# A change to a kernel

A Trainium2 kernel in raw Bass. Each change is traced through the code before it is run; then its result is given, and at the end why.

## The inputs

From the reference program:

~~~python
D_MODEL = 1024
BATCH = 1
SEQ = 1024
DEPTH = 2
DEC_BATCH = 8
DEC_SEQ = 1
PAST_LEN = 4096
PAGE_SIZE = 128
N_EVEN = (DEPTH + 1) // 2
N_ODD = DEPTH // 2
N_MEM = 256
NORM_EPS = 1e-6
RW_HD = 64
RW_W = D_MODEL // 2
RW_HEADS = RW_W // RW_HD
LORA_W = 64
LORA_A = 64
LORA_G = 128
RW_COLS = 3 * RW_W + LORA_W + LORA_A + LORA_G
RW_SPLITS = [RW_W, 2 * RW_W, 3 * RW_W, 3 * RW_W + LORA_W, 3 * RW_W + LORA_W + LORA_A]
RW_LN_EPS = RW_HD * 1e-5
LRU_W = D_MODEL // 2
LRU_BLOCKS = 8
LRU_BD = LRU_W // LRU_BLOCKS
CONV_W = 4
LRU_C = 8.0
AB_COLS = RW_COLS + 2 * LRU_W
MIX_W = RW_W + LRU_W
SB_HD = 64
SB_W = D_MODEL
SB_HEADS = SB_W // SB_HD
Q_BLOCK = 128
SB_BIAS_LO = -8.0
SB_BIAS_HI = -5.0
MEM_HEADS = 4
MEM_W = D_MODEL // 2
MEM_HD = MEM_W // MEM_HEADS
D_FF = -(-8 * D_MODEL // (3 * 256)) * 256
kernel_name = "rwkv7_rglru_stickbreak_hybrid_step"
~~~

The reference program's inputs, by name, type and shape:

~~~text
x_prompt: float32 [1, 1024, 1024]
x_sample: float32 [8, 1, 1024]
state_rwkv_wkv: float32 [1, 8, 8, 64, 64]
state_rwkv_shift: float32 [1, 8, 1792]
state_lru_h: float32 [1, 8, 512]
state_lru_conv: float32 [1, 8, 3, 512]
cache_sb_k: float32 [1, 320, 128, 16, 64]
cache_sb_v: float32 [1, 320, 128, 16, 64]
page_table: int32 [8, 32]
cache_mem_k: float32 [2, 8, 256, 4, 128]
cache_mem_v: float32 [2, 8, 256, 4, 128]
mem_prompt: float32 [1, 256, 1024]
g_mix: float32 [2, 1024]
g_mem: float32 [2, 1024]
g_memkv: float32 [2, 1024]
g_ffn: float32 [2, 1024]
wq_mem: float32 [2, 1024, 512]
wk_mem: float32 [2, 1024, 512]
wv_mem: float32 [2, 1024, 512]
wo_mem: float32 [2, 512, 1024]
qn_mem: float32 [2, 128]
kn_mem: float32 [2, 128]
w_ffn_gate: float32 [2, 1024, 2816]
w_ffn_up: float32 [2, 1024, 2816]
w_ffn_down: float32 [2, 2816, 1024]
w_in_ab: float32 [1, 1024, 2816]
mu_shift: float32 [1, 1792]
rw_w0: float32 [1, 512]
rw_w2: float32 [1, 64, 512]
rw_a0: float32 [1, 512]
rw_a2: float32 [1, 64, 512]
rw_g2: float32 [1, 128, 512]
rw_kk: float32 [1, 512]
rw_ka: float32 [1, 512]
rw_rk: float32 [1, 512]
rw_lnx_w: float32 [1, 512]
rw_lnx_b: float32 [1, 512]
lru_conv_w: float32 [1, 4, 512]
lru_conv_b: float32 [1, 512]
lru_wa: float32 [1, 8, 64, 64]
lru_ba: float32 [1, 512]
lru_wx: float32 [1, 8, 64, 64]
lru_bx: float32 [1, 512]
lru_lambda: float32 [1, 512]
w_out_ab: float32 [1, 1024, 1024]
w_qkv_sb: float32 [1, 1024, 3072]
w_out_sb: float32 [1, 1024, 1024]
sb_bias: float32 [1, 16]
~~~

## The kernel

This version passes the check below. Parts that the changes do not touch are left out, as marked.

~~~python
from contextlib import ExitStack, contextmanager
from collections import namedtuple
import numpy as np
import concourse.bass as bass
from concourse import mybir
F32 = mybir.dt.float32
F32R = mybir.dt.float32r
I32 = mybir.dt.int32
BF16 = mybir.dt.bfloat16
ALU = mybir.AluOpType
ACT = mybir.ActivationFunctionType
AX = mybir.AxisListType
ds = bass.DynSlice
P = 128
D = 1024
DT = D // P
T = 1024
TT = T // P
# ... lines 19 to 33 left out
HD = 64
C = 64
NC = T // C
MEM = 256
MH = 4
SBH = 16
PAGES = 32
# ... lines 41 to 109 left out
def load_inputs(nc, g, d, ps):
    NG = 2 * (TT + 1)
    with ExitStack() as mem:
        tok = mem.enter_context(tensor(nc, "tokens", [P, TT + 1, D], F32))
        rows = mem.enter_context(tensor(nc, "param_rows", [P, 2, P], F32))
        st = mem.enter_context(tensor(nc, "state_rows", [24, 3, RW_COLS], F32))
        with phase(nc, ("tok_in", TT + 1), "rows_in", "state_in", "turned", "taken_act", "taken_dve", "copied",
# ... lines 117 to 164 left out
            def _(pe):
                for n in range(NG):
                    t, half = n // 2, n % 2
# ... lines 168 to 227 left out
        last = pe.matmul(ps[:, 3 + c, 0:w], g.ident[0:32 * n, 32 * c:32 * c + 1].to_broadcast([32 * n, P]), room.rms[:, :],
                         start=True, stop=True)
# ... lines 230 to 253 left out
def project(nc, g, ps, tiles, kt, x, takes, gains=None, split=None, reload=None, spill=None, squares=None, early=()):
# ... lines 255 to 337 left out
def kept_in(places, after_spill=None):
    def take(act, s, m, banks):
        dst, scale = places[m]
        if m == after_spill:
            act.wait_ge(s.spilled, 16)
        act.activation(cols3(dst), banks, ACT.Copy, scale=scale).then_inc(s.taken, 1)
# ... lines 344 to 355 left out
def ffn_blocks():
    blocks = []
    for first in range(0, FF_T, HIDDEN):
# ... lines 359 to 373 left out
    kind, f, _ = FFN_BLOCKS[j]
# ... lines 375 to 377 left out
def b_pages(g, b, p):
    at = b * PAGES + p
    return g.pages[0:1, at:at + 1]
def ffn(nc, g, d, ps, layer, N, score=None):
    nb, w = cut(N)
    slots = 6 // nb
    def out_of(q):
        at = (q % slots) * nb
# ... lines 386 to 569 left out
def samples_ahead(nc, g, d, ps, score):
    chunks = [(c, min(512, FF - c)) for c in range(0, FF, 512)]
    blocks = []
# ... lines 573 to 588 left out
    with ExitStack() as mem:
        def sb(name, shape):
            return mem.enter_context(tensor(nc, name, shape))
# ... lines 592 to 605 left out
        with phase(nc, ("w_in", AHEAD), "used", "kept_act", "kept_dve", "turned", "made", "squared", "summed", "rooted",
# ... lines 607 to 614 left out
            def _(sp):
# ... lines 616 to 619 left out
                sp.wait_ge(s.copied, 2)
                sp.dma_start(score.rows, qrow[:, :]).then_inc(s.stored, 16)
                sp.wait_ge(s.stored, 16)
            @block.gpsimd
            def _(pool):
                pool.memset(hs[:, :, :], 0.0).then_inc(s.made, 1)
                pool.memset(hid[:, :, :], 0.0).then_inc(s.made, 1)
                pool.tensor_tensor(pick[:, :], g.ident[:, 0:NS], g.ident[:, 32:32 + NS], ALU.add).then_inc(s.made, 1)
                for n in range(2, LANES):
                    pool.wait_ge(s.made, n + 1)
                    pool.tensor_tensor(pick[:, :], pick[:, :], g.ident[:, 32 * n:32 * n + NS], ALU.add).then_inc(s.made, 1)
            @block.scalar
            def _(act):
                def norm(r):
                    if r:
                        act.wait_ge(s.added, 1)
                    act.activation(sq[:, :, :], X8, ACT.Square).then_inc(s.squared, 1)
                    act.wait_ge(s.summed, r + 1)
                    act.activation(rms[:, :], ps[:, 5, 0:NS], ACT.Sqrt, scale=1.0 / D, bias=g.epsc[:, 0:1]).then_inc(s.rooted, 1)
                norm(0)
                for n in range(0, NG, 2):
# ... lines 641 to 647 left out
                    act.activation(part[:, 0, 0:w], ps[:, 0, 0:w], ACT.Copy).then_inc(s.kept_act, 1)
                for half in range(2):
                    act.wait_ge(s.turned, NG - 1 + half)
                    act.activation(qrow[:, half * 512:(half + 1) * 512], ps[0:NS, 6 + half, :], ACT.Copy, scale=HD ** -0.5).then_inc(s.copied, 1)
            @block.vector
            def _(dve):
                def norm(r, gains):
# ... lines 655 to 657 left out
                    dve.tensor_tensor(sq[:, :, :], X8, rms[:, :].unsqueeze(1).to_broadcast([P, DT, NS]), ALU.mult).then_inc(s.scaled, 1)
# ... lines 659 to 663 left out
                for n in range(1, NG, 2):
# ... lines 665 to 672 left out
                    if n + 1 == turned_after["down"]:
                        dve.wait_ge(s.turned, turned_after["down"])
                        dve.tensor_tensor(X8, ps[:, 4, 0:DT * NS].rearrange("p (k b) -> p k b", b=NS), X8, ALU.add).then_inc(s.added, 1)
                        norm(1, COL["g_mix"] + DT)
            @block.tensor
            def _(pe):
# ... lines 679 to 698 left out
                def turn(n):
# ... lines 700 to 703 left out
                    else:
                        bank = {"gate": 2, "up": 3, "down": 4}[kind]
# ... lines 706 to 750 left out
def store_shift_rows(nc, g, d, ps, big, px):
    with ExitStack() as mem:
        rows = mem.enter_context(tensor(nc, "shift_rows", [16, 5, 512], F32))
        with phase(nc, "turned", "copied", "stored") as (s, block):
# ... lines 755 to 765 left out
            def _(act):
                act.wait_ge(s.turned, 1)
                act.activation(rows[0:9, 0:3, :], ps[0:9, 0:3, :], ACT.Copy).then_inc(s.copied, 1)
                act.activation(rows[0:9, 3, 0:256], ps[0:9, 3, 0:256], ACT.Copy).then_inc(s.copied, 1)
                act.activation(rows[0:11, 4, :], ps[0:11, 4, :], ACT.Copy).then_inc(s.copied, 1)
            @block.sync
            def _(sp):
                flat = rows[:, 0:4, :].rearrange("p a c -> p (a c)")
                sp.wait_ge(s.copied, 3)
                sp.dma_start(d.shift_p[0], flat[0:1, 0:RW_COLS]).then_inc(s.stored, 16)
                sp.dma_start(d.shift_s[0], flat[1:9, 0:RW_COLS]).then_inc(s.stored, 16)
                sp.dma_start(d.lru_conv_p[0, 0], rows[0:3, 4, :]).then_inc(s.stored, 16)
                sp.dma_start(d.lru_conv_s[0, :, 2, :], rows[3:11, 4, :]).then_inc(s.stored, 16)
                sp.wait_ge(s.stored, 64)
def rg_lru(nc, g, d, ps, px, gate):
    par, q = g.par, COL
    with ExitStack() as mem:
# ... lines 783 to 789 left out
        with phase(nc, "cleared", "w_in", "padded", "steps", "lam_x", "gated", "lam_exp", "lam_sum", "lam_log", "conv", "gates_a", "gates_x", "gate_sig",
# ... lines 791 to 796 left out
            def _(sp):
# ... lines 798 to 802 left out
                sp.wait_ge(s.rows, 1)
# ... lines 804 to 807 left out
            def _(dve):
# ... lines 809 to 812 left out
                dve.tensor_scalar(lam[:, 1, :], lam[:, 0, :], 1.0, None, ALU.add).then_inc(s.lam_sum, 1)
# ... lines 814 to 844 left out
                for k in range(LRU_T):
# ... lines 846 to 849 left out
                    dve.tensor_tensor(gr[:, k, T:NT], gr[:, k, T:NT], gi[:, k, T:NT], ALU.add).then_inc(s.scanned, 1)
# ... lines 851 to 855 left out
                dve.tensor_copy(h_rows[:, :], ps[0:9, 6, :]).then_inc(s.rows, 1)
            @block.tensor
            def _(pe):
                pe.wait_ge(s.w_in, 64)
                for k in range(LRU_T):
                    pe.wait_ge(s.conv, k + 1)
                    for o, done in ((0, s.gates_a), (1, s.gates_x)):
# ... lines 863 to 867 left out
                        last.then_inc(done, 1)
# ... lines 869 to 873 left out
            def _(act):
# ... lines 875 to 884 left out
                for k in range(LRU_T):
                    act.activation(xc[:, k, :], gr[:, k, :], ACT.Exp).then_inc(s.decayed, 1)
                    act.wait_ge(s.decayed, k + 1)
                    act.activation(gr[:, k, :], gr[:, k, :], ACT.Tanh, scale=-1.0).then_inc(s.tanhs, 1)
# ... lines 889 to 893 left out
def token_shift(nc, g, d, ps, big, w2a, g2, kept, masks):
    mu = COL["mu_shift"]
    with ExitStack() as mem:
        diff = mem.enter_context(tensor(nc, "diff", [P, 2, T], F32))
        sdiff = mem.enter_context(tensor(nc, "sample_diff", [P, RWC_T, NS], F32))
        with phase(nc, "w_in", "steps", "pool_steps", "shifted", "act_steps") as (s, block):
# ... lines 900 to 906 left out
            def _(dve):
# ... lines 908 to 915 left out
                for n, k in enumerate(order):
                    row = big[:, k, :]
                    link(dve.tensor_tensor(diff[:, n % 2, :], row[:, PAD - 1:PAD - 1 + T], row[:, PAD:PAD + T], ALU.subtract))
                    dve.scalar_tensor_tensor(row[:, PAD:PAD + T], diff[:, n % 2, :], g.par[:, mu + k:mu + k + 1],
                                             row[:, PAD:PAD + T], ALU.mult, ALU.add).then_inc(s.shifted, 1)
            @block.scalar
            def _(act):
                act.wait_ge(s.shifted, 2)
                act.wait_ge(s.steps, 4)
                act.activation(big[:, 13, PAD:PAD + NT], big[:, 13, PAD:PAD + NT], ACT.Sigmoid).then_inc(s.act_steps, 1)
                act.activation(big[0:64, 12, PAD:PAD + NT], big[0:64, 12, PAD:PAD + NT], ACT.Tanh).then_inc(s.act_steps, 1)
            @block.gpsimd
            def _(pool):
# ... lines 929 to 936 left out
                for h in range(2):
                    rows = slice(64 * h, 64 * h + 64)
                    def cut(m, pattern, base, mult, keep_where, shape=None):
                        v = masks[rows, m, :]
# ... lines 941 to 944 left out
                    cut(0, [[1, C]], 0, -1, ALU.is_gt)
                    cut(1, [[1, C]], 0, -1, ALU.is_ge)
                    cut(2, [[-1, C]], 0, 1, ALU.is_gt)
                    for lvl in range(6):
                        b = 1 << lvl
                        n = C // (2 * b)
                        v = masks[rows, 3 + lvl, :].rearrange("p (a b) -> p a b", b=2 * b)
                        link(pool.affine_select(out=v, in_=v, compare_op=ALU.is_ge, fill=0.0, base=0,
                                                pattern=[[-2 * b, n], [0, 2 * b]], channel_multiplier=1))
                        link(pool.affine_select(out=v, in_=v, compare_op=ALU.is_gt, fill=0.0, base=b,
                                                pattern=[[2 * b, n], [0, 2 * b]], channel_multiplier=-1))
                        link(pool.affine_select(out=v, in_=v, compare_op=ALU.is_ge, fill=0.0, base=-b,
                                                pattern=[[0, n], [1, 2 * b]], channel_multiplier=0))
                    v = masks[rows, 9, :].rearrange("p (a b) -> p a b", b=2)
                    link(pool.affine_select(out=v, in_=v, compare_op=ALU.is_equal, fill=0.0, base=-1,
# ... lines 960 to 965 stand in the diff
        def sb(name, shape):
            return mem.enter_context(tensor(nc, name, shape, F32))
        names = ["r", "k", "v", "lw", "cum", "a", "kk", "bonus", "e_cum", "e_neg", "e_prev", "tmp"]
        buf = {n: sb(f"pair_{n}", [P, NT]) for n in names}
        rs, ks, vs, lw, cum, a, kk, bonus, e_cum, e_neg, e_prev, tmp = (buf[n] for n in names)
        col = sb("pair_par", [P, 8])
        w2s, g2s = sb("w2_slice", [P, P]), sb("g2_slice", [P, P])
# ... lines 973 to 980 stand in the diff
        sa = sb("sample_sa", [P, NS])
        s_rows = sb("state_rows_out", [HD, P])
        inv, prod = sb("inverse", [P, T]), sb("level_product", [P, T])
        spare = [g.X[:, :, :].rearrange("p k c -> p (k c)")[:, n * T:(n + 1) * T] for n in range(4)]
# ... lines 985 to 990 stand in the diff
            return x[:, b * 512:(b + 1) * 512].rearrange("p (n c) -> p n c", c=64)
        def bank(b):
            return ps[:, b, :].rearrange("p (n c) -> p n c", c=64)
        def mask(m):
            return masks[:, m, :].unsqueeze(1).to_broadcast([P, 8, C])
        two = (0, 1)
        def blocks(half):
            for t in range(4):
                for cp in two:
                    for hp in two:
                        c = 2 * (4 * half + t) + cp
                        yield (slice(t * P + hp * 64, t * P + hp * 64 + 64), slice(64 * cp, 64 * cp + 64),
                               slice(64 * hp, 64 * hp + 64), slice(c * C, (c + 1) * C), 4 * half + t, hp)
        with phase(nc, "copied", "z_made", "a_made", "sig", "dve", "cummed", "exps", "sq", "ssum", "root",
                   "bon", "bsum", "ready", "turned", "tok_copied", "gram", "gram_taken", "level_t", "p_made",
# ... lines 1006 to 1012 stand in the diff
                sp.dma_start(s8[:, :, :], states[:, ds(i * P, P), :].rearrange("b p k -> p b k")).then_inc(s.s8_in, 16)
                sp.wait_ge(s.s8_done, 1)
                out_s = d.wkv_s[0].rearrange("b h v k -> b (h v) k")
                sp.dma_start(out_s[:, ds(i * P, P), :].rearrange("b p k -> p b k"), s8[:, :, :]).then_inc(s.stored, 16)
                sp.wait_ge(s.rows_c, 1)
                sp.dma_start(d.wkv_p[0, 0, ds(2 * i, 2), :, :].rearrange("h v k -> v h k"),
                             s_rows[:, :].rearrange("v (h k) -> v h k", h=2)).then_inc(s.stored, 16)
                sp.wait_ge(s.stored, 32)
            @block.gpsimd
            def _(pool):
                pool.tensor_copy(w2s[:, :], w2a[:, ds(i * P, P)]).then_inc(s.copied, 1)
# ... lines 1024 to 1030 stand in the diff
                        pool.wait_ge(s.p_taken, 2 * (lvl - 1))
                    for b in two:
                        pool.tensor_tensor(halves(tmp, b), halves(lt, b), mask(3 + lvl), ALU.mult).then_inc(s.level_t, 1)
            @block.vector
            def _(dve):
                link = linker(dve, s.dve)
                w0, a0, c_kk, c_ka, c_rk, lnw, lnb = (col[:, n:n + 1] for n in range(7))
                link(dve.tensor_copy(ks[:, :], big[:, ds(i + RWT, 1), PAD:PAD + NT].rearrange("p a c -> p (a c)")))
                dve.wait_ge(s.copied, 2)
                link(dve.tensor_scalar(col[:, 7:8], c_ka, -1.0, 1.0, ALU.mult, ALU.add))
# ... lines 1041 to 1046 left out
                link(dve.tensor_tensor_scan(cum[:, :], kept[:, :], lw[:, :], 0.0, ALU.mult, ALU.add))
                link(dve.tensor_tensor(e_prev[:, :], cum[:, :], lw[:, :], ALU.subtract))
                dve.sem_inc(s.cummed, 1)
                link(dve.tensor_scalar(bonus[:, :], a[:, :], c_ka, col[:, 7:8], ALU.mult, ALU.add))
                link(dve.tensor_tensor(ks[:, :], ks[:, :], bonus[:, :], ALU.mult))
                dve.wait_ge(s.copied, 3)
# ... lines 1053 to 1057 left out
                dve.sem_inc(s.k_inverted, 1)
                dve.wait_ge(s.bsum, 1)
                dve.wait_ge(s.v_copied, 1)
                link(dve.tensor_tensor(cols3(bonus[:, :]), bank3(ps, 4), cols3(vs[:, :]), ALU.mult))
                dve.wait_ge(s.k_spread, 1)
# ... lines 1063 to 1078 left out
                for n in range(1, 8, 2):
                    dve.wait_ge(s.turned, n + 1)
                    dst = (b_tok, a_tok, k_tok, v_tok)[n // 2]
                    dve.tensor_copy(dst[:, 512:1024], ps[:, n, :]).then_inc(s.tok_copied, 1)
                for n, (dst, m) in enumerate(((lt, 0), (inv, 9), (mak, 0), (mrb, 1), (mrk, 1))):
                    for h in two:
                        dve.wait_ge(s.gram, 2 * n + h + 1)
                        dve.tensor_tensor(tokm(dst)[:, :, h, :], bank((2 * n + h) % 6), mask(m), ALU.mult).then_inc(s.gram_taken, 1)
                dve.wait_ge(s.gram_taken, 10)
                idb = g.ident2[:, :].unsqueeze(1).to_broadcast([P, 8, C])
                for b in two:
                    link(dve.tensor_tensor(halves(inv_t, b), halves(lt, b), mask(3), ALU.mult))
                    link(dve.tensor_tensor(halves(inv_t, b), halves(inv_t, b), idb, ALU.add))
                    link(dve.tensor_tensor(halves(inv, b), halves(inv, b), idb, ALU.add))
                    dve.sem_inc(s.x_taken, 1)
                    dve.sem_inc(s.xt_taken, 1)
                for lvl in range(1, 6):
                    for b in two:
                        dve.wait_ge(s.xt_made, 2 * (lvl - 1) + b + 1)
                        if lvl < 5:
# ... lines 1099 to 1119 stand in the diff
                dve.sem_inc(s.y8, 1)
                dve.wait_ge(s.mean, 1)
                link(dve.scalar_tensor_tensor(cols3(e_cum[:, :]), bank3(ps, 2), -1.0 / HD, cols3(tmp[:, :]), ALU.mult, ALU.add))
                dve.sem_inc(s.cent, 1)
                dve.wait_ge(s.vroot, 1)
                link(dve.reciprocal(e_prev[:, 0:N4], e_prev[:, 0:N4]))
                dve.sem_inc(s.v_inverted, 1)
                dve.wait_ge(s.v_spread, 1)
                link(dve.tensor_tensor(cols4(e_cum[:, :]), cols4(e_cum[:, :]), ps[:, 4:8, 0:N4], ALU.mult))
                link(dve.tensor_scalar(e_cum[:, :], e_cum[:, :], lnw, lnb, ALU.mult, ALU.add))
                link(dve.tensor_tensor(e_cum[:, :], e_cum[:, :], bonus[:, :], ALU.add))
                dve.wait_ge(s.gsum, 1)
                row = big[:, ds(i, 1), PAD:PAD + NT].rearrange("p a (n c) -> p (a n) c", n=3)
                link(dve.tensor_tensor(row, bank3(ps, 0), cols3(e_cum[:, :]), ALU.mult))
            @block.scalar
            def _(act):
                w0, a0 = col[:, 0:1], col[:, 1:2]
                act.activation(vs[:, :], big[:, ds(i + 2 * RWT, 1), PAD:PAD + NT].rearrange("p a c -> p (a c)"), ACT.Copy).then_inc(s.v_copied, 1)
                act.wait_ge(s.copied, 2)
# ... lines 1139 to 1143 left out
                act.activation(tmp[:, :], kk[:, :], ACT.Square).then_inc(s.act_steps, 1)
                act.wait_ge(s.cummed, 1)
                act.activation(e_neg[:, :], cum[:, :], ACT.Exp, scale=-1.0).then_inc(s.exps, 1)
                act.activation(e_prev[:, :], e_prev[:, :], ACT.Exp).then_inc(s.exps, 1)
                act.activation(e_cum[:, :], cum[:, :], ACT.Exp).then_inc(s.exps, 1)
# ... lines 1149 to 1151 left out
                for n in range(0, 8, 2):
                    act.wait_ge(s.turned, n + 1)
                    dst = (b_tok, a_tok, k_tok, v_tok)[n // 2]
                    act.activation(dst[:, 0:512], ps[:, n, :], ACT.Copy).then_inc(s.act_steps, 1)
                for lvl in range(1, 6):
                    for b in two:
                        act.wait_ge(s.p_made, 2 * (lvl - 1) + b + 1)
# ... lines 1159 to 1174 stand in the diff
                act.wait_ge(s.cent, 1)
                act.activation(e_neg[:, :], e_cum[:, :], ACT.Square).then_inc(s.csq, 1)
                act.wait_ge(s.var, 1)
                act.activation(e_prev[:, 0:N4], ps[:, 5, 0:N4], ACT.Sqrt, scale=1.0 / HD, bias=g.epsc[:, 1:2]).then_inc(s.vroot, 1)
            @block.tensor
            def _(pe):
                def head_sums(x, first, done):
                    for n in range(3):
                        last = pe.matmul(ps[:, first + n, 0:N3], g.blockones[:, :], x[:, n * N3:(n + 1) * N3], start=True, stop=True)
                    last.then_inc(done, 1)
                def packed_sums(x, bank_at, done):
# ... lines 1186 to 1188 left out
                    last.then_inc(done, 1)
                def unpack(x, first, done):
                    for n in range(4):
                        rows = masks[:, 10 + 2 * n:12 + 2 * n, :].rearrange("p a c -> p (a c)")
                        last = pe.matmul(ps[:, first + n, 0:N4], rows, x[:, 0:N4], start=True, stop=True)
                    last.then_inc(done, 1)
                def block_row(w, x, first, done):
                    for n in range(3):
                        last = pe.matmul(ps[:, first + n, 0:N3], w, x[:, PAD + n * N3:PAD + (n + 1) * N3], start=True, stop=True)
                    last.then_inc(done, 1)
                pe.wait_ge(s.copied, 1)
                block_row(w2s[0:64, :], big[0:64, 12, :], 0, s.z_made)
                block_row(w2s[64:128, :], big[64:128, 12, :], 3, s.a_made)
                pe.wait_ge(s.act_steps, 1)
# ... lines 1203 to 1207 left out
                pe.wait_ge(s.k_inverted, 1)
                unpack(tmp, 0, s.k_spread)
                pe.wait_ge(s.ready, 4)
                for n in range(8):
                    src = (a, kk, ks, vs)[n // 2]
                    for t in range(4):
                        tt = 4 * (n % 2) + t
# ... lines 1215 to 1217 left out
                for n, (l, r) in enumerate(gram):
                    for h in two:
                        g_at = 2 * n + h
                        hp = slice(64 * h, 64 * h + 64)
                        if g_at < 6:
                            if g_at % 2:
                                pe.wait_ge(s.tok_copied, g_at // 2 + 1)
                            else:
                                pe.wait_ge(s.act_steps, 2 + g_at // 2)
                        else:
                            pe.wait_ge(s.gram_taken, g_at - 5)
                        for c in range(NC):
                            cp, cols = slice(64 * (c % 2), 64 * (c % 2) + 64), slice(c * C, (c + 1) * C)
# ... lines 1231 to 1234 left out
                for lvl in range(1, 6):
                    for b in two:
                        pe.wait_ge(s.level_t, 2 * (lvl - 1) + b + 1)
                        pe.wait_ge(s.x_taken, 2 * (lvl - 1) + b + 1)
                        for at, cp, hp, _, tt, h in blocks(b):
                            m = slice(tt * P + h * 64, tt * P + h * 64 + 64)
                            last = pe.matmul(ps[cp, b, at], tmp[cp, m], inv[cp, m], start=True, stop=True)
                        last.then_inc(s.p_made, 1)
                    for b in two:
                        pe.wait_ge(s.p_taken, 2 * (lvl - 1) + b + 1)
                        pe.wait_ge(s.xt_taken, 2 * (lvl - 1) + b + 1)
                        if lvl < 5:
                            for at, cp, hp, _, tt, h in blocks(b):
                                m = slice(tt * P + h * 64, tt * P + h * 64 + 64)
                                last = pe.matmul(ps[cp, 2 + b, at], inv_t[cp, m], prod[cp, m], start=True, stop=True)
                            last.then_inc(s.x_made, 1)
                        for at, cp, hp, _, tt, h in blocks(b):
                            m = slice(tt * P + h * 64, tt * P + h * 64 + 64)
                            last = pe.matmul(ps[cp, 4 + b, at], prod[cp, m], inv_t[cp, m], start=True, stop=True)
                        last.then_inc(s.xt_made, 1)
                pe.wait_ge(s.xt_taken, 12)
                for cp in two:
                    cpr = slice(64 * cp, 64 * cp + 64)
                    for tt in range(TT):
                        for h in two:
                            hpr = slice(64 * h, 64 * h + 64)
                            m = slice(tt * P + h * 64, tt * P + h * 64 + 64)
# ... lines 1262 to 1277 stand in the diff
                        pe.wait_ge(s.spread_used, n - 1)
# ... lines 1279 to 1315 stand in the diff
                pe.wait_ge(s.rows_c, 1)
                packed_sums(e_neg, 5, s.var)
                pe.wait_ge(s.cent, 1)
                block_row(g2s[:, :], big[:, 13, :], 0, s.gsum)
                pe.wait_ge(s.v_inverted, 1)
                unpack(e_prev, 4, s.v_spread)
def sample_step(dve, link, s, g, ps, s8, t8, p8, sa, vec, vs8, y):
    order = [1, 0, 2, 3, 4]
    def fill(n):
        if n >= 2:
            dve.wait_ge(s.spread_made, n - 1)
        link(dve.tensor_tensor(t8[:, n % 2, :, :], g.ident2[:, :].unsqueeze(1).to_broadcast([P, NS, HD]),
                               vec[:, order[n], :].unsqueeze(2).to_broadcast([P, NS, HD]), ALU.mult))
        dve.sem_inc(s.spread, 1)
    def spread(n):
        dve.wait_ge(s.spread_made, n + 1)
        return ps[:, 6 + n % 2, :].rearrange("p (b k) -> p b k", k=HD)
    fill(0)
    fill(1)
    for n in range(5):
# ... lines 1336 to 1341 left out
        elif n < 4:
            rows = (sa, vs8)[n - 2]
            link(dve.tensor_tensor(p8[:, :, :], x, rows[:, :].unsqueeze(2).to_broadcast([P, NS, HD]), ALU.mult))
            link(dve.tensor_tensor(s8[:, :, :], s8[:, :, :], p8[:, :, :], ALU.add))
        else:
# ... lines 1347 to 1349 left out
            dve.sem_inc(s.y8, 1)
# ... lines 1351 to 1370 left out
def memory_middle(nc, g, d, ps, layer, Q, KA, mt):
    scale = P ** -0.5
    NQ = NS * MH
    qn, gain = COL["qn_mem"] + layer, COL["g_memkv"] + layer * DT
    with ExitStack() as mem:
        def sb(name, shape):
            return mem.enter_context(tensor(nc, name, shape))
# ... lines 1378 to 1384 left out
        qd, prod = sb("q_diag", [P, 2, MH, P]), sb("products", [P, 2, 512])
# ... lines 1386 to 1394 left out
        with phase(nc, ("w_in", 2), "v_in", "squared", "summed", "rooted", "inverted", "spread", "scaled", "m_sums", "m_rms", "m_rstd",
# ... lines 1396 to 1411 left out
            def _(pool):
                pool.wait_ge(s.scaled, 3 * MH)
                pool.wait_ge(s.m_sums, 10)
                for b in range(NS):
                    if b >= 2:
                        pool.wait_ge(s.s_spread, b - 1)
                    pool.tensor_tensor(qd[:, b % 2, :, :], g.ident[:, :].unsqueeze(1).to_broadcast([P, MH, P]),
                                       Q[:, :, T + b:T + b + 1].to_broadcast([P, MH, P]), ALU.mult).then_inc(s.diag, 1)
            @block.scalar
            def _(act):
# ... lines 1422 to 1434 left out
                act.activation(ss[:, 2:4], ss[:, 0:2], ACT.Sqrt, scale=1.0 / D, bias=g.epsc[:, 0:1]).then_inc(s.m_rms, 1)
# ... lines 1436 to 1438 left out
                act.activation(cols3(rms[:, :]), bank3(ps, 0), ACT.Sqrt, scale=1.0 / P, bias=g.epsc[:, 0:1]).then_inc(s.rooted, 1)
# ... lines 1440 to 1446 left out
                act.activation(ss[:, 4:12], ss[:, 4:12], ACT.Sqrt, scale=1.0 / P, bias=g.epsc[:, 0:1]).then_inc(s.k_rms, 1)
                act.wait_ge(s.k_turned, 1)
                for t in range(2):
                    act.activation(kt[:, :, t * P:(t + 1) * P], ps[:, t, :].rearrange("p (h c) -> p h c", h=MH), ACT.Copy).then_inc(s.kt_taken, 1)
                act.wait_ge(s.v_made, 2)
                act.activation(vtok[:, :, :], ps[:, 2:4, :], ACT.Copy).then_inc(s.v_taken, 1)
                def keep_out(u):
                    h, half = u // 4, u % 4 // 2
                    act.wait_ge(s.valued, u + 1)
                    act.activation(Q[:, h, half * 512:(half + 1) * 512], ps[:, 4 + half, :], ACT.Copy).then_inc(s.out, 1)
                for u in range(PAIRS + 3):
# ... lines 1458 to 1468 left out
                    if u == 13:
                        act.wait_ge(s.p_turned, 1)
                        act.activation(pt8[:, :, :], ps[:, 7, MEM:MEM + 2 * NQ].rearrange("p (t n) -> p t n", t=2), ACT.Copy).then_inc(s.p_taken, 1)
                    if u == 15:
                        for r in range(2):
                            act.wait_ge(s.s_valued, r + 1)
                            act.activation(prod[:, r, :], ps[:, 6 + r, :], ACT.Copy).then_inc(s.vals_taken, 1)
                    if 1 <= u <= PAIRS:
# ... lines 1477 to 1479 left out
                        act.activation(pt[:, (u - 1) % 2, :], ps[:, 2 + (u - 1) % 2, :], ACT.Copy).then_inc(s.taken, 1)
# ... lines 1481 to 1483 left out
            def _(dve):
# ... lines 1485 to 1498 left out
                for n in range(3):
                    if n < 2:
                        invert(n + 1)
                    cols = slice(n * N3, (n + 1) * N3)
# ... lines 1503 to 1519 left out
                for u in range(PAIRS + 1):
                    if u < PAIRS:
                        dve.wait_ge(s.scored, u + 1)
                        link(dve.tensor_reduce(stat[:, u % 2, 0:2], score(u), AX.X, ALU.max))
                        dve.tensor_scalar(stat[:, u % 2, 2:4], stat[:, u % 2, 0:2], -scale, None, ALU.mult).then_inc(s.shift, 1)
                    if u:
# ... lines 1526 to 1528 left out
                        dve.tensor_tensor(probs(u - 1), probs(u - 1), st[:, 4:6].unsqueeze(2).to_broadcast([P, 2, MEM]), ALU.mult).then_inc(s.normed, 1)
                    if u < NS:
                        score_sample(u)
                    if u == 10:
                        dve.wait_ge(s.z_turned, 1)
                        link(dve.tensor_reduce(stat8[:, 0:1], ps[0:NQ, 7, 0:MEM], AX.X, ALU.max))
                        dve.tensor_scalar(stat8[:, 1:2], stat8[:, 0:1], -scale, None, ALU.mult).then_inc(s.z_shift, 1)
# ... lines 1536 to 1542 left out
            def _(pe):
# ... lines 1544 to 1550 left out
                def memory_rows(n, t, done):
                    for k in range(DT):
                        last = pe.matmul(ps[:, 2 * n + t, :], mg[:, k, t * P:(t + 1) * P], W[n][:, k, :], start=k == 0, stop=k == DT - 1)
                    last.then_inc(done, 1)
# ... lines 1555 to 1611 left out
                def values(u):
                    h, at = u // 4, u % 4
# ... lines 1614 to 1616 left out
                    elif at % 2 == 0:
                        pe.wait_ge(s.out, 2 * (h - 1) + at // 2 + 1)
# ... lines 1619 to 1678 left out
def sb_values(nc, g, d, ps, H, V):
    QC, KP, SLOTS = 256, 2, 3
    NQ, NK = D // QC, DT // KP
    with ExitStack() as mem:
# ... lines 1683 to 1685 left out
        rows = raw[:, :, :, :].rearrange("p s k c -> p (s k) c")[96:P, 0:NQ, :]
# ... lines 1687 to 1691 left out
        with phase(nc, ("w_in", SLOTS), "w_high", ("w_low", 2), "made", "taken_act", "taken_dve", "rows_taken", "stored") as (s, block):
            @block.sync
            def _(sp):
                for q in range(NQ + 1):
# ... lines 1696 to 1700 left out
                    if q:
                        sp.wait_ge(s.taken_act, q * TT // 2)
                        sp.wait_ge(s.taken_dve, q * TT // 2)
# ... lines 1704 to 1706 left out
                sp.dma_start(d.sb_v_s[0, :, 0].rearrange("b (q h) c -> b q (h c)", q=NQ), rows[32 - NS:32, :, :]).then_inc(s.stored, 16)
# ... lines 1708 to 1718 left out
            def _(pe):
                for q in range(NQ):
                    hi, lo = W[q % 2].hi, W[q % 2].lo
                    for t in range(TT + 1):
                        if t < TT:
                            c, out = t * P, ps[:, t, 0:QC]
                            if q:
                                pe.wait_ge(s.taken_dve if t % 2 else s.taken_act, ((q - 1) * TT + t) // 2 + 1)
# ... lines 1727 to 1767 left out
def sb_store_keys(nc, g, d, ps, QK):
    with ExitStack() as mem:
        rows = mem.enter_context(tensor(nc, "k_rows", [P, TT + 1, D]))
# ... lines 1771 to 1783 left out
def sample_plan():
    plan = {}
    def at(step, what):
        plan.setdefault(step, []).append(what)
    for b in range(NS):
        first = 15 * b // 2
# ... lines 1790 to 1795 left out
def sb_attention(nc, g, d, ps, QK, V, cache_logits):
    two = (0, 1)
# ... lines 1798 to 1807 left out
    for step in steps:
        for _, b in planned(step, "tri"):
# ... lines 1810 to 1815 left out
        for _, b in planned(step, "column"):
# ... lines 1817 to 1819 left out
    with ExitStack() as mem:
        def sb(name, shape, dt=F32):
            return mem.enter_context(tensor(nc, name, shape, dt))
# ... lines 1823 to 1842 left out
        with phase(nc, ("z", 2), ("z_read", 2), ("broken", 2), ("scanned", 2), ("att", 2), ("t_made", 2), ("t_free", 2), ("pv", 2),
# ... lines 1844 to 1927 left out
            def _(act):
# ... lines 1929 to 1946 left out
                def take_out(n):
# ... lines 1948 to 1950 left out
                    first, second = ((0, 6) if n % 8 == 3 else (2, 4))
# ... lines 1952 to 1983 left out
            def _(pe):
# ... lines 1985 to 1987 left out
                def done(ins, key):
# ... lines 1989 to 2015 left out
                def values(n):
# ... lines 2017 to 2021 left out
                    at = out_slot(tq) * P
# ... lines 2023 to 2028 left out
                def value_pair(b, n):
# ... lines 2030 to 2036 left out
                    for o in two:
                        at = att[:, b % 2, PAGES - 1 - (2 * n + o):1024:PAGES]
# ... lines 2039 to 2043 left out
                for step in steps:
                    pairs = [(b, n) for _, b, n in planned(step, "values")]
# ... lines 2046 to 2069 left out
def store_outputs(nc, g, d, ps):
    with ExitStack() as mem:
        rows = mem.enter_context(tensor(nc, "y_rows", [P, TT + 1, D]))
        turn_rows(nc, g, ps, lambda k: g.X[:, k, :], rows, d.y_prompt[0], d.y_sample[:, 0, :])
def turn_rows(nc, g, ps, tile, out, to_prompt, to_samples):
    with phase(nc, "turned", "taken_act", "taken_dve", "stored") as (s, block):
        NG = 2 * (TT + 1)
        @block.tensor
        def _(pe):
            for n in range(NG):
                t, half = n // 2, n % 2
# ... lines 2081 to 2111 left out
    probe = ctx.enter_context(nc.semaphore("first"))
    FIRST_SEM[0] = probe.num
    with ctx:
        def sb(name, shape, dt=F32):
            return ctx.enter_context(tensor(nc, name, shape, dt))
# ... lines 2117 to 2123 left out
        ps = ctx.enter_context(nc.psum_tensor("ps", [P, 8, 512], F32))
# ... lines 2125 to 2154 left out
    program(nc, record(rows=aps, **aps))
    r = _run(nc, [arrays], core_ids=[0])
    return tuple(r.results[0][f"out_{name}"] for name, _ in OUTS)
~~~

## The check

Each version is built for the chip and then run in the instruction-level simulator with its race detector on. The run must end, and the outputs must be finite and agree with the reference within bounds. A version can fail by a data race, a semaphore race, a deadlock, NaN or inf, wrong values, a read of memory that it has not written, or a refusal by the build. The simulator fills memory that was never written with NaN and refuses most reads of bytes that still belong to an earlier tile.

## Change 1, to the kernel above

~~~diff
--- before.py
+++ after.py
@@ -960,6 +960,7 @@
                                             pattern=[[-2, C // 2], [0, 2]], channel_multiplier=1))
                     link(pool.affine_select(out=v, in_=v, compare_op=ALU.is_equal, fill=0.0, base=0,
                                             pattern=[[0, C // 2], [1, 2]], channel_multiplier=0))
+U_AT = (8, 16)
 def rwkv_pair(nc, g, d, ps, big, w2a, g2, kept, masks, i):
     par = g.par
     with ExitStack() as mem:
@@ -973,8 +974,7 @@
         vec = sb("sample_vec", [P, 5, NS])
         vs8 = sb("sample_v", [P, NS])
         dend = sb("chunk_decay", [P, NC])
-        S = sb("state", [P, 3, HD])
-        u = sb("u", [P, 2, 2, HD])
+        S = sb("state", [P, 1, HD])
         s8 = sb("sample_state", [P, NS, HD])
         t8 = sb("sample_tmp", [P, 2, NS, HD])
         p8 = sb("sample_prod", [P, NS, HD])
@@ -985,6 +985,7 @@
         a_tok, b_tok, k_tok, v_tok = spare
         inv_t, lt, mak, mrb, mrk = (x[:, 0:T] for x in (lw, cum, e_cum, e_neg, e_prev))
         gt, hh = kk[:, 0:T], ks[:, 0:T]
+        gt_tok, step, added, states = (x[:, 0:T] for x in (cum, e_cum, a, vs))
         def tokm(x):
             return x.rearrange("p (t h c) -> p t h c", t=TT, h=2)
         def halves(x, b):
@@ -1006,7 +1007,7 @@
                    "p_taken", "x_made", "x_taken", "xt_made", "xt_taken", "g_made", "g_taken", "u_made", "u_taken",
                    "s_made", "s_taken", "y_made", "y_taken", "vec_taken", "spread", "spread_made", "spread_used",
                    "s8_in", "s8_done", "stored", "mean", "cent", "csq", "var", "vroot", "gsum", "rows_t", "rows_c",
-                   "decayed", "y8", "act_steps", "k_inverted", "k_spread", "v_inverted", "v_spread", "v_copied") as (s, block):
+                   "ys_made", "s_zero", "m_made", "m_taken", "n_made", "n_taken", "y8", "act_steps", "k_inverted", "k_spread", "v_inverted", "v_spread", "v_copied") as (s, block):
             @block.sync
             def _(sp):
                 states = d.state_rwkv_wkv[0].rearrange("b h v k -> b (h v) k")
@@ -1024,7 +1025,6 @@
                 pool.tensor_copy(col[:, 0:7], par[:, ds(COL["rw_w0"] + i, 7, 4)]).then_inc(s.copied, 1)
                 pool.tensor_copy(rs[:, :], big[:, ds(i, 1), PAD:PAD + NT].rearrange("p a c -> p (a c)")).then_inc(s.copied, 1)
                 pool.tensor_copy(g2s[:, :], g2[:, ds(i * P, P)]).then_inc(s.copied, 1)
-                pool.memset(S[:, 0, :], 0.0).then_inc(s.copied, 1)
                 pool.wait_ge(s.gram_taken, 10)
                 for lvl in range(1, 6):
                     if lvl > 1:
@@ -1099,21 +1099,32 @@
                             dve.wait_ge(s.x_made, 2 * (lvl - 1) + b + 1)
                             dve.tensor_tensor(halves(inv, b), bank(2 + b), halves(inv, b), ALU.add).then_inc(s.x_taken, 1)
                         dve.tensor_tensor(halves(inv_t, b), bank(4 + b), halves(inv_t, b), ALU.add).then_inc(s.xt_taken, 1)
+                def take_u(half):
+                    dve.wait_ge(s.u_made, half + 1)
+                    to = tokm(hh)[:, 4 * half:4 * half + 4, :, :]
+                    dve.tensor_tensor(to, ps[:, 4:6, 256 * half:256 * half + 256].rearrange("p h (t c) -> p t h c", c=HD), to, ALU.add).then_inc(s.u_taken, 1)
+                dve.memset(states[:, 0:HD], 0.0).then_inc(s.s_zero, 1)
+                for cp in two:
+                    dve.wait_ge(s.m_made, cp + 1)
+                    dve.tensor_tensor(tokm(step)[:, :, cp, :], bank(cp), idb, ALU.add).then_inc(s.m_taken, 1)
+                for cp in two:
+                    dve.wait_ge(s.n_made, cp + 1)
+                    dve.tensor_tensor(tokm(added)[:, :, cp, :], bank(2 + cp), dend[:, cp:NC:2].unsqueeze(2).to_broadcast([P, TT, HD]),
+                                      ALU.mult).then_inc(s.n_taken, 1)
+                dve.wait_ge(s.n_taken, 2)
+                dve.wait_ge(s.s_zero, 1)
                 dve.wait_ge(s.s8_in, 16)
                 sample_step(dve, link, s, g, ps, s8, t8, p8, sa, vec, vs8, tmp)
-                dve.wait_ge(s.g_taken, 6)
                 for c in range(NC):
-                    dve.wait_ge(s.u_made, c + 1)
-                    rows = slice(64 * (c % 2), 64 * (c % 2) + 64)
-                    if c >= 2:
-                        dve.wait_ge(s.y_made, c - 1)
-                    dve.tensor_tensor(u[rows, (c // 2) % 2, :, :], ps[rows, 4:6, 0:HD],
-                                      tokm(hh)[rows, c // 2, :, :], ALU.add).then_inc(s.u_taken, 1)
                     dve.wait_ge(s.s_made, c + 1)
-                    dve.wait_ge(s.decayed, c + 1)
-                    dve.scalar_tensor_tensor(S[:, (c + 1) % 2, :], ps[:, 6 + c % 2, 0:HD], dend[:, c:c + 1], S[:, 2, :],
-                                             ALU.mult, ALU.add).then_inc(s.s_taken, 1)
+                    after = states[:, (c + 1) * HD:(c + 2) * HD] if c + 1 < NC else S[:, 0, :]
+                    dve.scalar_tensor_tensor(after, ps[:, 6 + c % 2, 0:HD], dend[:, c:c + 1],
+                                             tokm(added)[:, c // 2, c % 2, :], ALU.mult, ALU.add).then_inc(s.s_taken, 1)
+                    if c == U_AT[0] + 1:
+                        take_u(0)
+                take_u(1)
                 dve.wait_ge(s.y_taken, 1)
+                dve.wait_ge(s.y_made, NC)
                 for cp in two:
                     y = tokm(tmp[:, 0:T])[:, :, cp, :]
                     link(dve.tensor_tensor(y, y, bank(2 + cp), ALU.add))
@@ -1159,16 +1170,12 @@
                         if lvl > 1:
                             act.wait_ge(s.xt_made, 2 * (lvl - 1))
                         act.activation(halves(prod, b), bank(b), ACT.Copy).then_inc(s.p_taken, 1)
-                for n, dst in enumerate((gt, prod, hh)):
+                for n, dst in enumerate((gt, prod, gt_tok, hh)):
                     for b in two:
                         act.wait_ge(s.g_made, 2 * n + b + 1)
                         to = tokm(dst)[:, :, b, :] if n == 0 else halves(dst, b)
-                        act.activation(to, bank(2 * n + b), ACT.Copy).then_inc(s.g_taken, 1)
-                for c in range(NC):
-                    if c:
-                        act.wait_ge(s.s_taken, c)
-                    act.activation(S[:, 2, :], S[:, c % 2, :], ACT.Copy, scale=dend[:, c:c + 1]).then_inc(s.decayed, 1)
-                act.wait_ge(s.y_made, NC)
+                        act.activation(to, bank((0, 2, 6, 4)[n] + b), ACT.Copy).then_inc(s.g_taken, 1)
+                act.wait_ge(s.ys_made, NC)
                 act.activation(tmp[:, 0:T].rearrange("p (b c) -> p b c", b=2), ps[:, 0:2, :], ACT.Copy).then_inc(s.y_taken, 1)
                 act.wait_ge(s.rows_t, 1)
                 act.activation(s_rows[:, :], ps[0:HD, 5, 0:P], ACT.Copy).then_inc(s.rows_c, 1)
@@ -1262,16 +1269,30 @@
                             last = pe.matmul(ps[hpr, cp, tt * C:(tt + 1) * C], a_tok[cpr, m], inv_t[cpr, m],
                                              start=True, stop=True)
                     last.then_inc(s.g_made, 1)
-                for n, (l, r) in enumerate(((mak, v_tok), (inv_t, prod))):
+                pe.wait_ge(s.act_steps, 5)
+                pe.wait_ge(s.tok_copied, 4)
+                for n, (l, r) in enumerate(((mak, v_tok), (inv_t, a_tok), (inv_t, prod))):
                     for b in two:
-                        if n:
+                        if n == 2:
                             pe.wait_ge(s.g_taken, 3 + b)
                         for at, cp, hp, _, tt, h in blocks(b):
                             m = slice(tt * P + h * 64, tt * P + h * 64 + 64)
-                            last = pe.matmul(ps[cp, 2 * (n + 1) + b, at], l[cp, m], r[cp, m], start=True, stop=True)
+                            last = pe.matmul(ps[cp, (2, 6, 4)[n] + b, at], l[cp, m], r[cp, m], start=True, stop=True)
                         last.then_inc(s.g_made, 1)
-                pe.wait_ge(s.act_steps, 5)
-                pe.wait_ge(s.tok_copied, 4)
+                def by_parity(first, pairs, done):
+                    for cp in two:
+                        cpr = slice(64 * cp, 64 * cp + 64)
+                        for tt in range(TT):
+                            for h in two:
+                                m = slice(tt * P + h * 64, tt * P + h * 64 + 64)
+                                for n, (l, r) in enumerate(pairs):
+                                    last = pe.matmul(ps[64 * h:64 * h + 64, first + cp, tt * C:(tt + 1) * C], l[cpr, m], r[cpr, m],
+                                                     start=n == 0, stop=n == len(pairs) - 1)
+                        last.then_inc(done, 1)
+                pe.wait_ge(s.g_taken, 6)
+                by_parity(0, [(gt_tok, b_tok)], s.m_made)
+                pe.wait_ge(s.g_taken, 8)
+                by_parity(2, [(k_tok, v_tok), (b_tok, hh)], s.n_made)
                 for n in range(5):
                     pe.wait_ge(s.spread, n + 1)
                     if n >= 2:
@@ -1279,37 +1300,47 @@
                     pe.matmul(ps[:, 6 + n % 2, :], g.blockones[:, :], t8[:, n % 2, :, :].rearrange("p b k -> p (b k)"),
                               start=True, stop=True).then_inc(s.spread_made, 1)
                 pe.wait_ge(s.spread_used, 5)
-                pe.wait_ge(s.g_taken, 6)
-                pe.wait_ge(s.copied, 5)
+                def state(c, h):
+                    return states[64 * h:64 * h + 64, c * HD:(c + 1) * HD]
+                def chunk_u(half):
+                    for at, cp, hp, cols, tt, h in blocks(half):
+                        last = pe.matmul(ps[cp, 4 + h, tt * HD:(tt + 1) * HD], gt[hp, cols], state(2 * tt + (cp.start // 64), h), start=True, stop=True)
+                    last.then_inc(s.u_made, 1)
+                def chunk_y(c):
+                    cpr = slice(64 * (c % 2), 64 * (c % 2) + 64)
+                    for h in two:
+                        m = slice(c // 2 * P + h * 64, c // 2 * P + h * 64 + 64)
+                        y = ps[64 * h:64 * h + 64, 2 + c % 2, c // 2 * C:(c // 2 + 1) * C]
+                        pe.matmul(y, v_tok[cpr, m], mrk[cpr, m], start=True, stop=False)
+                        last = pe.matmul(y, hh[cpr, m], mrb[cpr, m], start=False, stop=True)
+                    last.then_inc(s.y_made, 1)
+                pe.wait_ge(s.m_taken, 2)
+                pe.wait_ge(s.n_taken, 2)
+                pe.wait_ge(s.s_zero, 1)
                 for c in range(NC):
-                    tt, cp = c // 2, c % 2
-                    cpr = slice(64 * cp, 64 * cp + 64)
-                    ub = (c // 2) % 2
                     cols = slice(c * C, (c + 1) * C)
                     if c:
                         pe.wait_ge(s.s_taken, c)
                     for h in two:
-                        hpr = slice(64 * h, 64 * h + 64)
-                        last = pe.matmul(ps[cpr, 4 + h, 0:HD], gt[hpr, cols], S[hpr, c % 2, :], start=True, stop=True)
-                    last.then_inc(s.u_made, 1)
-                    heads = [(slice(64 * h, 64 * h + 64), slice(tt * P + h * 64, tt * P + h * 64 + 64),
-                              u[cpr, ub, h, :], ps[64 * h:64 * h + 64, 6 + cp, 0:HD],
-                              ps[64 * h:64 * h + 64, c // 8, (c % 8) * C:(c % 8 + 1) * C],
-                              ps[64 * h:64 * h + 64, 2 + cp, tt * C:(tt + 1) * C]) for h in two]
-                    for hpr, m, _, new, y_s, y in heads:
-                        pe.matmul(y_s, S[hpr, c % 2, :], rs[hpr, cols], start=True, stop=True)
-                        pe.matmul(new, k_tok[cpr, m], v_tok[cpr, m], start=True, stop=False)
-                        pe.matmul(y, v_tok[cpr, m], mrk[cpr, m], start=True, stop=False)
-                    pe.wait_ge(s.u_taken, c + 1)
-                    for hpr, m, uh, new, _, y in heads:
-                        last = pe.matmul(new, b_tok[cpr, m], uh, start=False, stop=True)
+                        last = pe.matmul(ps[64 * h:64 * h + 64, 6 + c % 2, 0:HD], step[64 * h:64 * h + 64, cols], state(c, h), start=True, stop=True)
                     last.then_inc(s.s_made, 1)
-                    for hpr, m, uh, new, _, y in heads:
-                        last = pe.matmul(y, uh, mrb[cpr, m], start=False, stop=True)
-                    last.then_inc(s.y_made, 1)
+                    for h in two:
+                        last = pe.matmul(ps[64 * h:64 * h + 64, c // 8, (c % 8) * C:(c % 8 + 1) * C], state(c, h), rs[64 * h:64 * h + 64, cols],
+                                         start=True, stop=True)
+                    last.then_inc(s.ys_made, 1)
+                    if c == U_AT[0]:
+                        chunk_u(0)
+                    if U_AT[0] + 2 <= c < U_AT[0] + 6:
+                        pe.wait_ge(s.u_taken, 1)
+                        for n in two:
+                            chunk_y(2 * (c - U_AT[0] - 2) + n)
+                chunk_u(1)
+                pe.wait_ge(s.u_taken, 2)
+                for c in range(NC // 2, NC):
+                    chunk_y(c)
                 pe.wait_ge(s.y_taken, 1)
                 pe.wait_ge(s.s_taken, NC)
-                pe.transpose(ps[0:HD, 5, 0:P], S[:, NC % 2, :], g.ident[:, :]).then_inc(s.rows_t, 1)
+                pe.transpose(ps[0:HD, 5, 0:P], S[:, 0, :], g.ident[:, :]).then_inc(s.rows_t, 1)
                 pe.wait_ge(s.y8, 2)
                 head_sums(tmp, 2, s.mean)
                 pe.wait_ge(s.csq, 1)
~~~

### Trace

1. The diff in order.
   - `U_AT = (8, 16)` is added. `S` shrinks to one slot and `u` goes.
   - Aliases are added: `gt_tok` on `cum`, `step` on `e_cum`, `added` on `a`, `states` on `vs`.
   - Semaphores: `decayed` is dropped; `ys_made`, `s_zero`, `m_made`, `m_taken`, `n_made` and `n_taken` are new.
   - Pool: the memset of `S` and its `copied` increment go.
   - DVE: a zero for state 0, two takes each of banks 0,1 and 2,3, a shorter chunk loop, `take_u` from banks 4,5.
   - ACT: a fourth take (banks 6,7) enters the g sequence. The decay loop goes, and `y_taken` now follows `ys_made`.
   - PE: a second g product, `by_parity`, `chunk_u`, `chunk_y`, a new chunk loop, and the transpose from `S[:, 0, :]`.

2. Algebra of the recurrence. The old form is S' = dend·(S + k^T v + b^T u), with u = gt^T S + hh. The new `step` bank is `gt_tok[cpr, m]` as lhsT against `b_tok`, that is gt_tok^T b_tok, indexed [k_in, k_out]. As lhsT against the state it gives b^T gt_tok S. Adding `idb` supplies the S term. `n_made` gives k^T v + b^T hh, multiplied by `dend`. The last operation is psum·dend + added, which equals the old form.

3. Layout. `tokm(step)[:, :, cp, :]` takes bank cp, block tt, into column tt·128 + cp·64 = 64c for c = 2tt+cp, and the loop reads `cols` = 64c. `added` is read as `[:, c // 2, c % 2, :]`, the same place. `dend[:, cp:NC:2]` has 8 entries against TT = 8. The one PSUM input per DVE instruction is legal.

4. g sequence. PE order after `gt` (banks 0,1; g_made 1,2): mak·v in 2,3 (3,4), inv_t·a_tok in 6,7 (5,6), inv_t·prod in 4,5 (7,8). ACT uses `(0, 2, 6, 4)[n] + b` and waits for 2n+b+1, so n=2 waits for 5,6 on 6,7 and n=3 for 7,8 on 4,5. These match. PE's `g_taken` 3+b covers each half of prod. `inv_t^T a_tok` is the transpose of `gt`, stored by halves and read with `m`: consistent.

5. Are banks 6,7 free for the new product? They last held the transposes n=6 (ACT) and n=7 (DVE). PE waits for `act_steps` 5 (one Square plus four copies) and `tok_copied` 4 just before. Gram uses banks modulo 6. Both are closed.

6. Aliases, last old reader against first new writer.
   - `gt_tok` overwrites `lt`: Pool reads it for all levels, PE waits for `level_t` 10, then g_made 5 releases ACT.
   - `step` overwrites `mak`: PE's read precedes the matmul that raises `m_made`, and the Trainium skill's TensorE page says matmuls complete in program order.
   - `added` overwrites `a`, and `states[:, 0:HD]` overwrites `vs`: their transposes precede `turned` 8 and the gram products precede `gram` 10, both waited on by DVE. DVE's own read of `vs` for `bonus` is linked. Sample columns lie from T upward and are untouched.

7. Does the dropped `copied` 5 wait expose `rs` or `g2s`? It was the printed cover for `g2s` on PE. Pool's order is w2s, col, rs, g2s, then the level products. PE waits for `level_t`, raised by later Pool instructions. The Trainium skill's GPSIMD page says each core starts N+1 only after its share of N, and completion needs all eight cores, so a completed level product implies g2s written. PE's read of `g2s` comes after `level_t` 10, and its reads of `rs` come after its wait for `ready` 4. Closed, though only transitively.

8. Is `dend` covered once DVE no longer waits for `decayed`? Its writer stands in left-out lines. If ACT wrote it, g_taken 8 comes after it on ACT's FIFO and leads through PE to `n_made` before DVE's read. If DVE wrote it, its neighbours there are linked. Nothing printed makes a hazard.

9. Banks 0–3. `by_parity(0)` waits for g_taken 6, so the old reads of 0,1 and 2,3 are over. `by_parity(2)` waits for g_taken 8, so hh is complete. Each two-product group is issued back to back, start then no start, before another start touches the bank; no bits are lost. y_s uses banks 0,1 only after `m_taken` 2, and chunk_y uses 2,3 only after `n_taken` 2.

10. Chunk loop by hand.
   - c=0: PE has `s_zero` 1; it writes bank 6, s_made 1; DVE writes states 64:128, s_taken 1.
   - c=1: waits for s_taken 1, bank 7.
   - c=2: s_taken 2 means bank 6 was read.
   - c=8: s_taken 8, so states 0..8 exist; `chunk_u(0)` needs 0..7 and raises u_made 1.
   - DVE at c=9 raises s_taken 10 and then runs `take_u(0)`.
   - PE at c=10 waits for s_taken 10, then u_taken 1. No cycle.
   - c=10..13 issue chunk_y 0..7, reading hh columns for tt 0..3, the ones just updated.
   - c=15: DVE writes `S[:, 0, :]`; `chunk_u(1)` needs states 8..15 and state 15 came with s_taken 15.
   - u_taken 2 precedes chunk_y 8..15, so y_made reaches 16 and ys_made 16.

11. `take_u` shapes. `chunk_u` writes `ps[cp, 4 + h, tt * HD]`; half 0 spans columns 0:256, half 1 256:512. The rearranged view is [P, 4, 2, 64], the same as `tokm(hh)[:, 4*half:4*half+4]`. The in-place add matches element for element. The earlier PE read of hh for `n_made` precedes u_made. Row tiles: bank 4+h is fed only by rows 64h, so no row tiles mix in one bank.

12. Sample spread on 6,7. gt_tok was taken (g_taken 8) before it, and `spread_used` 5 still stands before the chunk loop. DVE takes m and n before `sample_step`, and PE makes them before its spread waits, so the order agrees. DVE waits for `n_taken` 2 before reading `added`.

13. Tail. The transpose writes bank 5 after u_taken 2, y_taken 1 and s_taken 16. DVE's read of banks 2,3 waits for y_made 16. ACT's write of `tmp` waits for ys_made 16. The later `e_cum` write follows `mean`, after every use of `step`.

14. Builder matters. `idb` is defined earlier in the same function, `states` in the sync block is a separate local, and SBUF shrinks. Five more semaphores net; the total cannot be formed, but the growth is small.

15. Weighing: the riskiest new access is PE's read of `g2s` and `rs` without the old `copied` 5 wait, closed by `level_t` and, for `rs`, by `ready` 4. Next is `gt_tok` over `lt`, closed by `level_t` through g_made. The forecast is that the version runs to the end with matching values.

Verdict before the run: it passes the check (chance of passing: 86 in 100).

### Result

The version passed the check. It also gave the right result on a Trainium2 chip.

## Why change 1 passed

A near version failed with a data race:

~~~text
PsumBankConflict: PSUM bank conflict (core 0): PE WRITE(ps) and the earlier PE WRITE(ps) both use PSUM bank 4, partitions 0-31, and nothing orders them: the earlier instruction is PE instruction #2676 and engine PE is only synchronized with PE instructions through #2669. PSUM collision: two Tensor Engine matmuls from different row tiles (stationary operands at SBUF partitions 0 and 64, tiling mode 64x64) write the same PSUM bank quadrant (partitions 0-63 and 0-63) without ordering. The PE array runs different row tiles of one tiling mode concurrently; on trn2 this is NRT error 1004 (PSUM_COLLISION) at 4 or more fp32 columns per matmul and silently wrong sums at 1-2 columns.
[cut]
~~~

From that version to this one:

~~~diff
--- before.py
+++ after.py
@@ -1102,5 +1102,6 @@
                 def take_u(half):
                     dve.wait_ge(s.u_made, half + 1)
-                    dve.tensor_tensor(halves(hh, half), bank(4 + half), halves(hh, half), ALU.add).then_inc(s.u_taken, 1)
+                    to = tokm(hh)[:, 4 * half:4 * half + 4, :, :]
+                    dve.tensor_tensor(to, ps[:, 4:6, 256 * half:256 * half + 256].rearrange("p h (t c) -> p t h c", c=HD), to, ALU.add).then_inc(s.u_taken, 1)
                 dve.memset(states[:, 0:HD], 0.0).then_inc(s.s_zero, 1)
                 for cp in two:
@@ -1304,5 +1305,5 @@
                 def chunk_u(half):
                     for at, cp, hp, cols, tt, h in blocks(half):
-                        last = pe.matmul(ps[cp, 4 + half, at], gt[hp, cols], state(2 * tt + (cp.start // 64), h), start=True, stop=True)
+                        last = pe.matmul(ps[cp, 4 + h, tt * HD:(tt + 1) * HD], gt[hp, cols], state(2 * tt + (cp.start // 64), h), start=True, stop=True)
                     last.then_inc(s.u_made, 1)
                 def chunk_y(c):
~~~

The place most easily broken is `chunk_u`. Its stationary operand `gt[hp, cols]` starts at partition 0 or 64 according to the head, while its output partitions `cp` follow the chunk parity. Both heads of one chunk therefore come from different row tiles and write the same partitions.

The rule, from the message and the Trainium skill's PSUM page, is that different row tiles of one tiling mode must not write one bank quadrant unordered. The line `ps[cp, 4 + h, tt * HD:(tt + 1) * HD]` gives each head, hence each row tile, its own bank. `take_u` gathers both banks with `ps[:, 4:6, 256 * half:256 * half + 256]`. The old kernel separated them the same way with `ps[cpr, 4 + h, 0:HD]`.

The near version wrote `ps[cp, 4 + half, at]`. With half 0, both heads went to bank 4. The message names stationary operands at partitions 0 and 64, writes to partitions 0-63 by both, and PE instruction #2676 unordered because PE was synchronized only through #2669. Disjoint columns do not help, since the rule goes by bank and quadrant.

The other new products hold too. `by_parity` and `chunk_y` choose the bank by the parity that is also the row tile. The chunk loop's `step` and `state(c, h)` products put each row tile's output on its own partitions `64 * h`.

The trace in hindsight. The forecast was right. Step 11 decided it: bank 4+h is fed only by rows 64h, which is exactly what the near version lacked. Step 9 cleared banks 0 to 3 for reads and accumulation bits but did not test the row tiles of `by_parity` and `chunk_y`; the code keeps them apart. The last step ranked `g2s` and `rs` as riskiest instead of the `chunk_u` bank choice. Step 8 rested on left-out lines for the writer of `dend`; the simulator reported no race there, and the chip run gave the right result.

To carry over. When half-array matmuls are regrouped into shared PSUM banks, list for each one the stationary operand's start partition, the bank and the output partitions. Unordered writes from different row tiles of one tiling mode must differ in bank or in quadrant; different columns are not enough.
